# A change to a kernel

A Trainium2 kernel in raw Bass. Each change is traced through the code before it is run; then its result is given, and at the end why.

## The inputs

From the reference program:

~~~python
D_MODEL = 1024
BATCH = 1
SEQ = 2048
DEPTH = 1
DEC_BATCH = 1
DEC_SEQ = 512
PAST_LEN = 128
GRID_W = 64
ATT_HEADS = 8
ATT_HEAD_DIM = 64
D_ATT = ATT_HEADS * ATT_HEAD_DIM
WIN_ROWS = 8
WIN_COLS = 16
SSM_HEADS = 8
SSM_HEAD_DIM = 64
D_SSM = SSM_HEADS * SSM_HEAD_DIM
SSM_GROUPS = 2
D_STATE = 128
D_CONV = 5
CHUNK = 128
D_MIX = D_ATT + D_SSM
CONV_CH = D_SSM + 2 * SSM_GROUPS * D_STATE
D_IN_PROJ = 3 * D_ATT + D_SSM + CONV_CH + 2 * SSM_HEADS
D_FF = ((8 * D_MODEL + 3 * 256 - 1) // (3 * 256)) * 256
EPS = 1e-6
kernel_name = 'hymba_natten_ssd_encoder'
_drawn_inputs = setup_inputs
def setup_inputs(seed: int = 0) -> dict:
    key = jax.random.key(seed)
    ks = jax.random.split(key, 24)
    f32 = jnp.float32
    L = DEPTH
    def nrm(k, shape, scale):
        return jax.random.normal(k, shape, f32) * scale
    def gain(k, shape):
        return 1.0 + 0.05 * jax.random.normal(k, shape, f32)
    def dt_bias(k):
        u = jax.random.uniform(k, (L, SSM_HEADS), f32)
        dt = jnp.exp(u * (math.log(0.1) - math.log(0.001)) + math.log(0.001))
        return dt + jnp.log(-jnp.expm1(-dt))
    return {
        'x_prompt': jax.random.normal(ks[0], (BATCH, SEQ, D_MODEL), f32),
        'x_sample': jax.random.normal(ks[1], (DEC_BATCH, DEC_SEQ, D_MODEL), f32),
        'norm1_w': gain(ks[2], (L, D_MODEL)),
        'w_in': nrm(ks[3], (L, D_MODEL, D_IN_PROJ), D_MODEL ** -0.5),
        'q_norm_w': gain(ks[4], (L, ATT_HEAD_DIM)),
        'k_norm_w': gain(ks[5], (L, ATT_HEAD_DIM)),
        'rpb': nrm(ks[6], (L, ATT_HEADS, 2 * WIN_ROWS - 1, 2 * WIN_COLS - 1), 0.1),
        'conv_w': nrm(ks[7], (L, D_CONV, CONV_CH), D_CONV ** -0.5),
        'conv_b': nrm(ks[8], (L, CONV_CH), 0.01),
        'dt_bias_f': dt_bias(ks[9]),
        'dt_bias_b': dt_bias(ks[10]),
        'A_log_f': jnp.log(jax.random.uniform(ks[11], (L, SSM_HEADS), f32, 1.0, 16.0)),
        'A_log_b': jnp.log(jax.random.uniform(ks[12], (L, SSM_HEADS), f32, 1.0, 16.0)),
        'D_skip': gain(ks[13], (L, SSM_HEADS)),
        'ssm_norm_w': gain(ks[14], (L, D_SSM)),
        'w_out': nrm(ks[15], (L, D_MIX, D_MODEL), D_MIX ** -0.5),
        'norm2_w': gain(ks[16], (L, D_MODEL)),
        'w_gate': nrm(ks[17], (L, D_MODEL, D_FF), D_MODEL ** -0.5),
        'w_up': nrm(ks[18], (L, D_MODEL, D_FF), D_MODEL ** -0.5),
        'w_down': nrm(ks[19], (L, D_FF, D_MODEL), D_FF ** -0.5),
    }
def setup_inputs(seed=0):
    import zlib
    import numpy as np
    out = dict(_drawn_inputs(seed))
    spreads = {}
    factors = {'q_norm_w': 8.0, 'k_norm_w': 8.0, 'rpb': 6.425, 'conv_b': 6.035, 'D_skip': 6.128}
    for name, (base, spread) in spreads.items():
        noise = np.random.default_rng([zlib.crc32(name.encode()), seed]).standard_normal(out[name].shape)
        drawn = base * np.exp(spread * noise) if base else spread * noise
        out[name] = __import__('jax').numpy.asarray(drawn.astype(out[name].dtype))
    for name, factor in factors.items():
        out[name] = (out[name] * factor).astype(out[name].dtype)
    return out
~~~

## The kernel

This version passes the check below. Parts that the changes do not touch are left out, as marked.

~~~python
from contextlib import ExitStack, contextmanager
import concourse.bass as bass
from concourse import mybir
ALU = mybir.AluOpType
ACT = mybir.ActivationFunctionType
AX_X = mybir.AxisListType.X
F32 = mybir.dt.float32
F32R = mybir.dt.float32r
BF16 = mybir.dt.bfloat16
P = 128
D_MODEL = 1024
D_FF = 2816
TB = 512
SEQ, DEC_SEQ = 2048, 512
T = SEQ + DEC_SEQ
# ... lines 16 to 18 left out
TT = TB // P
HEADS = 8
HEAD = 64
D_ATT = HEADS * HEAD
D_SSM = HEADS * HEAD
# ... lines 24 to 29 left out
GRID_W = 64
# ... lines 31 to 38 left out
    def sem(name):
        held.append(nc.alloc_semaphore(prefix + name))
        return held[-1]
# ... lines 42 to 48 left out
def in_proj_phase(nc, x, w_in, cols, qk_w, ident_dram, q_s, k_s, v_s, z_s, dtT, xbcT, xcT):
# ... lines 50 to 58 left out
    with ExitStack() as ctx:
        def sb(name, shape, dt=F32):
            return ctx.enter_context(nc.sbuf_tensor("i_" + name, shape, dt))
        sem = ctx.enter_context(phase_semaphores(nc, "i_"))
        def some(name, n):
            return [sem(f"{name}{i}") for i in range(n)]
        ident = sb("ident", [P, P])
        par_cols = sb("cols", [P, KD, 8])
        qk_rows = sb("qk_rows", [P, 2, HEAD])
        q_gain = sb("q_gain", [P, HEAD])
# ... lines 69 to 96 left out
        const_loaded = sem("const_loaded")
# ... lines 98 to 149 left out
        def _(sp):
            w_src = w_in.rearrange("(k p) c -> p k c", p=P)
            x_src = x.rearrange("(t p) d -> p t d", p=P)
            sp.dma_start(ident[:], ident_dram).then_inc(const_loaded, 16)
            sp.dma_start(par_cols[:], cols).then_inc(const_loaded, 16)
            sp.dma_start(qk_rows[:], qk_w).then_inc(const_loaded, 16)
# ... lines 156 to 183 left out
            sp.dma_start(dt_raw[:], w_src[:, :, LAST:LAST + P]).then_inc(const_loaded, 16)
# ... lines 185 to 194 left out
            def store(tb, s, conv):
# ... lines 196 to 201 left out
                if s == 3:
                    sp.wait_ge(const_loaded, 16 * 4)
# ... lines 204 to 237 left out
        def _(act):
            def split_slot(tb, s):
# ... lines 240 to 245 left out
                act.copy(w_hi[:, par], raw[:, par]).then_inc(slot_hi_done[par], 1)
# ... lines 247 to 256 left out
            def h_high(tb, u):
                tok = slice(u * P, (u + 1) * P)
                act.wait_ge(h_f_done, TT * tb + u + 1)
                act.copy(h_hi[:, :, tok], h_f[:, :, tok]).then_inc(h_hi_done, 1)
# ... lines 261 to 277 left out
            def head_rstd(tb, s, u):
                m = tb * 2 + (s - 9) // 2
                act.wait_ge(ss_done[u], m + 1)
                act.activation(ss_ln[:, u], ss[:, u], ACT.Ln, scale=1.0 / HEAD, bias=eps[:]).then_inc(ln_done[u], 1)
                act.wait_ge(ln_done[u], m + 1)
                act.activation(rstd[:, u], ss_ln[:, u], ACT.Exp, scale=-0.5).then_inc(rstd_done[u], 1)
            def token_block(tb, more, conv):
                for s in range(SLOTS):
                    if s + 1 < SLOTS or more:
                        split_slot(tb, s + 1)
                    if s < 4:
                        for ft in (2 * s, 2 * s + 1):
# ... lines 290 to 292 left out
                            act.copy(ev[:, u], acc[:, u]).then_inc(ev_ready[u], 1)
                    if s == 3:
                        act.wait_ge(dt_ready, tb + 1)
                        act.wait_ge(dt_stored, 16 * tb)
                        act.copy(dt_ev[96:P], ps_dt[96:P]).then_inc(dt_ev_ready, 1)
# ... lines 298 to 319 left out
            act.wait_ge(const_loaded, 16 * 4)
            act.copy(dt_hi[:], dt_raw[:]).then_inc(dt_hi_done, 1)
# ... lines 322 to 333 left out
        def _(dve):
            def split_slot(tb, s):
                par, n = s % 2, tb * (SLOTS // 2) + s // 2
                dve.wait_ge(slot_hi_done[par], n + 1)
                dve.tensor_tensor(w_lo[:, par], raw[:, par], w_hi[:, par].bitcast(F32), ALU.subtract) \
# ... lines 339 to 343 left out
            def gain_h(tb, u):
                dve.wait_ge(h_turned, TT * tb + u + 1)
                dve.wait_ge(h_lo_done, TT * tb)
                dve.tensor_tensor(h_f[:, :, u * P:(u + 1) * P], ps_turn[:],
                                  par_cols[:, :, 0:1].broadcast_to([P, KD, P]), ALU.mult).then_inc(h_f_done, 1)
# ... lines 349 to 362 left out
            def head_scale(tb, s, u):
# ... lines 364 to 368 left out
                dve.tensor_tensor(ev[:, u].rearrange("p (h d) -> p h d", h=HEADS),
                                  acc[:, u].rearrange("p (h d) -> p h d", h=HEADS),
                                  rstd[:, u].unsqueeze(2).broadcast_to([P, HEADS, HEAD]), ALU.mult) \
# ... lines 372 to 399 left out
            dve.wait_ge(const_loaded, 16 * 4)
            dve.scalar_tensor_tensor(q_gain[:], qk_rows[:, 0], HEAD ** -0.5, qk_rows[:, 1], ALU.mult, ALU.mult) \
# ... lines 402 to 408 left out
            dve.tensor_tensor(dt_lo[:], dt_raw[:], dt_hi[:].bitcast(F32), ALU.subtract).then_inc(dt_lo_done, 1)
# ... lines 410 to 413 left out
        def _(pool):
            def h_low(tb, u):
                tok = slice(u * P, (u + 1) * P)
                pool.wait_ge(h_hi_done, TT * tb + u + 1)
                pool.tensor_tensor(h_lo[:, :, tok], h_f[:, :, tok], h_hi[:, :, tok].bitcast(F32), ALU.subtract) \
                    .then_inc(h_lo_done, 1)
            def token_block(tb, more, conv):
                for u in range(TT):
                    pool.wait_ge(q_scaled[u], tb + 1)
                    view = ev[:, u].rearrange("p (h d) -> p h d", h=HEADS)
                    pool.tensor_tensor(view, view, q_gain[:].unsqueeze(1).broadcast_to([P, HEADS, HEAD]), ALU.mult) \
# ... lines 425 to 438 left out
        def _(pe):
            def turn(tb, u):
                pe.wait_ge(xn_done, TT * tb + u + 1)
                pe.wait_ge(h_f_done, TT * tb + u)
                for k in range(KD):
                    last = pe.transpose(ps_turn[:, k], x_t[:, u, k * P:(k + 1) * P], ident[:])
                last.then_inc(h_turned, 1)
            def token_block(tb, more, conv):
                pe.wait_ge(h_lo_done, TT * (tb + 1))
                for s in range(SLOTS):
                    par = s % 2
                    pe.wait_ge(slot_lo_done[par], tb * (SLOTS // 2) + s // 2 + 1)
                    if s < 4:
                        hi = w_hi[:, par].rearrange("p (k c) -> p k c", k=KD)
                        lo = w_lo[:, par].rearrange("p (k c) -> p k c", k=KD)
                        for half in range(2):
                            ft = 2 * s + half
                            u, c = ft % 4, slice(half * P, (half + 1) * P)
# ... lines 457 to 468 left out
                    if s >= 4:
# ... lines 470 to 472 left out
                        for u in range(TT):
                            tok = slice(u * P, (u + 1) * P)
                            if kh == 0:
                                pe.wait_ge(ev_ready[u], tb * USES + USE[s])
                            for k in range(KH):
                                last = split_products(pe, acc[:, u], h_hi[:, kh * KH + k, tok], h_lo[:, kh * KH + k, tok],
                                                      hi[:, k], lo[:, k], kh + k == 0, kh * KH + k == KD - 1)
                            if kh == 1:
                                last.then_inc(acc_ready[u], 1)
                            if s == 11 and u == 1 and more:
                                turn(tb + 1, 3)
                        if kh == 0:
                            last.then_inc(half_done, 1)
                    if s in (8, 9, 10) and more:
                        turn(tb + 1, s - 8)
            pe.wait_ge(const_loaded, 16 * 4)
            for u in range(TT):
                turn(0, u)
            blocks(pe, token_block)
def attention_phase(nc, q_s, k_s, v_s, bias_pad, copies, masks, ident_dram, mixT):
    NT = 20
    COLT = 4
    BANDS = NT // COLT
    NTOK = T // P
    FIRST = [0, 1, 3, 5, 8]
    COUNT = [3, 4, 4, 3, 2]
    BIAS_ROW = [4, 0, 0, 0, 4]
    COL = [0, 8, 24, 32]
    BIAS_COL = [16, 8, 8, 0]
    ROWS = T // GRID_W
    KG = ROWS // 4
    LAG_TURN, LAG_PV = 2, 3
    GROUP_AT = {0: 0, 3: 1, 7: 2, 11: 3, 15: 4}
    MASK0, MASKS = HEAD, 48
    BR, BC = 16, 48
    with ExitStack() as ctx:
        def sb(name, shape, dt=F32):
            return ctx.enter_context(nc.sbuf_tensor("a_" + name, shape, dt))
        sem = ctx.enter_context(phase_semaphores(nc, "a_"))
        def some(name, n):
            return [sem(f"{name}{i}") for i in range(n)]
        ident = sb("ident", [P, P])
        mask_raw = sb("mask_raw", [P, 2, T])
        qa = [sb(f"qa{i}", [P, T], F32R) for i in range(2)]
        qb = [sb(f"qb{i}", [P, T], F32R) for i in range(2)]
        ka = [sb(f"ka{i}", [P, T], F32R) for i in range(2)]
        kb = [sb(f"kb{i}", [P, T], F32R) for i in range(2)]
# ... lines 520 to 527 stand in the diff
        top = sb("top", [P, 4])
        neg_top = sb("neg_top", [P, 4])
        total = sb("total", [P, 4])
        inv = sb("inv", [P, 4])
        outT = sb("outT", [P, T])
        ps_s = [ctx.enter_context(nc.psum_tensor(f"a_ps_s{i}", [P, TB], F32)) for i in range(2)]
        ps_p = [ctx.enter_context(nc.psum_tensor(f"a_ps_p{i}", [P, TT, P], F32)) for i in range(2)]
        ps_q = ctx.enter_context(nc.psum_tensor("a_ps_q", [P, TT, P], F32))
        ps_ka = ctx.enter_context(nc.psum_tensor("a_ps_ka", [P, TT, P], F32))
        ps_kb = ctx.enter_context(nc.psum_tensor("a_ps_kb", [P, TT, P], F32))
# ... lines 538 to 543 stand in the diff
        bias_loaded = some("bias_loaded", 2)
        hi_made = sem("hi_made")
        st_made = sem("st_made")
        st_step = sem("st_step")
        q_turned = sem("q_turned")
        k_turned = sem("k_turned")
        qa_out = sem("qa_out")
        qb_out = sem("qb_out")
        ka_out = sem("ka_out")
        kb_out = sem("kb_out")
        scored = sem("scored")
        score_seen = sem("score_seen")
        topped = sem("topped")
        biased = sem("biased")
        exped = sem("exped")
        inverted = sem("inverted")
        scaled = sem("scaled")
        p_turned = sem("p_turned")
        p_out = sem("p_out")
        weighed = sem("weighed")
        o_out = sem("o_out")
        o_stored = some("o_stored", BANDS)
        def wait(eng, s, n):
            if not isinstance(n, int) or n > 0:
                eng.wait_ge(s, n)
        def pairs(eng, body):
            body(0, True, False)
# ... lines 571 to 576 stand in the diff
            return (head[0], 1) if head[1] == 0 else (head[0] + 1, 0)
        def behind(head, a, lag, first):
            if a >= lag:
                return head, a - lag
            if first and head[1] == 0:
                return None
            return ((head[0], 0) if head[1] == 1 else (head[0] - 1, 1)), a - lag + NT
# ... lines 584 to 591 stand in the diff
            skewed = copies[BIAS_SKEW:BIAS_SKEW + 16 * (PITCH - 1)].rearrange("(j x) -> j x", j=16)
            def load_qk(head):
                d = bass.ds(number(head) * HEAD, HEAD)
                sp.dma_start(q_raw[:, head[1]], q_src[:, :, d]).then_inc(qk_loaded[head[1]], 16)
                sp.dma_start(k_raw[:, head[1]], k_src[:, :, d]).then_inc(qk_loaded[head[1]], 16)
            def load_bias(head):
                for i in range(8):
                    at = bass.ds(number(head) * (PR * PC) + (7 - i) * PC, BR * PC)
                    src = skewed[:, at].rearrange("j (r c) -> j r c", c=PC)[:, :, 0:BC]
                    sp.dma_start(bias[16 * i:16 * i + 16, head[1]], src).then_inc(bias_loaded[head[1]], 16)
            def load_v(head):
                d = bass.ds(number(head) * HEAD, HEAD)
                for c in range(COLT):
# ... lines 605 to 613 stand in the diff
            load_bias((0, 0))
            load_bias((0, 1))
            load_v((0, 1))
            with sp.Fori(0, HEADS // 2 - 1) as i:
                for par in range(2):
                    head = (i, par)
                    sp.wait_ge(st_made, BANDS * (number(head) + 1))
                    load_qk((i + 1, par))
                    sp.wait_ge(topped, NT * (number(head) + 1))
                    load_bias((i + 1, par))
                    sp.wait_ge(weighed, NT * (number(head) + 1))
                    load_v((i + 1, par))
        @block.gpsimd
        def _(pool):
# ... lines 628 to 638 stand in the diff
                    head = (i, par)
                    ahead = not (last and par == 1)
                    for a in range(NT):
                        if ahead and a in GROUP_AT:
                            split_low(following(head), GROUP_AT[a])
            for g in range(BANDS):
                split_low((0, 0), g)
            pairs(pool, pair)
            for b in range(BANDS):
                pool.wait_ge(o_stored[b], 16 * HEADS // 2)
        @block.vector
        def _(dve):
            def out_q(head, g):
                n, cols = BANDS * number(head) + g, slice(g * TB, (g + 1) * TB)
                wait(dve, scored, NT * (number(head) - 1))
                dve.wait_ge(q_turned, n + 1)
                dve.tensor_copy(qa[head[1]][:, cols].rearrange("p (t i j) -> p t i j", t=COLT, i=8),
                                ps_q[:].rearrange("p t c -> p (t c)").rearrange("p (i t j) -> p t i j", i=8, t=COLT)) \
                   .then_inc(qa_out, 1)
            def out_k_low(head, g):
                n, cols = BANDS * number(head) + g, slice(g * TB, (g + 1) * TB)
                wait(dve, scored, NT * (number(head) - 1))
                dve.wait_ge(k_turned, n + 1)
                dve.tensor_copy(kb[head[1]][0:HEAD, cols], ps_kb[0:HEAD].rearrange("p t c -> p (t c)")) \
                   .then_inc(kb_out, 1)
            def add_bias(head, a):
                G, b, c = NT * number(head) + a, a // COLT, a % COLT
                rows = COUNT[b] * 4
                n = COUNT[b] * P
                if a == 0:
                    dve.wait_ge(bias_loaded[head[1]], 16 * 8 * (head[0] + 1))
                dve.wait_ge(scored, G + 1)
                wait(dve, p_turned, G - 3)
                dve.sem_inc(score_seen, 1)
                dve.tensor_tensor_reduce(
                    prob[:, a % 4, 0:n].rearrange("p (r c) -> p r c", c=32),
                    ps_s[a % 2][:, 0:n].rearrange("p (r c) -> p r c", c=32),
                    bias[:, head[1], BIAS_ROW[b]:BIAS_ROW[b] + rows, BIAS_COL[c]:BIAS_COL[c] + 32],
                    1.0, LOWEST, ALU.add, ALU.max, top[:, a % 4:a % 4 + 1]).then_inc(topped, 1)
            def negate(head, a):
                G = NT * number(head) + a
                dve.wait_ge(topped, G + 1)
                dve.tensor_scalar(neg_top[:, a % 4:a % 4 + 1], top[:, a % 4:a % 4 + 1], -1.0, None, ALU.mult) \
                   .then_inc(biased, 1)
            def invert(head, a):
                G = NT * number(head) + a
                dve.wait_ge(exped, G + 1)
                dve.reciprocal(inv[:, a % 4:a % 4 + 1], total[:, a % 4:a % 4 + 1]).then_inc(inverted, 1)
            def scale(head, a):
                G, n = NT * number(head) + a, COUNT[a // COLT] * P
                dve.wait_ge(inverted, G + 1)
                dve.tensor_scalar(prob[:, a % 4, 0:n], prob[:, a % 4, 0:n], inv[:, a % 4:a % 4 + 1], None, ALU.mult) \
                   .then_inc(scaled, 1)
            def out_band(head, b):
                lo = HEAD * head[1]
                dve.wait_ge(weighed, NT * number(head) + COLT * (b + 1))
                if head[1] == 0:
                    wait(dve, o_stored[b], 16 * head[0])
                dst = outT[lo:lo + HEAD, b * TB:(b + 1) * TB].rearrange("p (i t j) -> p t i j", i=8, t=COLT)
                src = ps_o[lo:lo + HEAD].rearrange("p t (i j) -> p t i j", i=8)
                dve.tensor_copy(dst, src).then_inc(o_out, 1)
            def pair(i, first, last):
                for par in range(2):
                    head = (i, par)
                    ahead = not (last and par == 1)
                    for a in range(NT):
                        add_bias(head, a)
                        negate(head, a)
                        late = behind(head, a, 1, first)
                        if late:
                            invert(*late)
                            scale(*late)
                        if ahead and a - 3 in GROUP_AT:
                            out_q(following(head), GROUP_AT[a - 3])
                        if ahead and a - 4 in GROUP_AT:
                            out_k_low(following(head), GROUP_AT[a - 4])
# ... lines 715 to 728 stand in the diff
            scale(end, NT - 1)
            out_band(end, BANDS - 1)
        @block.scalar
        def _(act):
            def split_high(head, g):
                n, par = BANDS * number(head) + g, head[1]
# ... lines 735 to 743 stand in the diff
                act.wait_ge(qa_out, n + 1)
                act.copy(qb[head[1]][0:HEAD, cols], qa[head[1]][0:HEAD, cols].bitcast(F32)).then_inc(qb_out, 1)
            def out_k(head, g):
                n, cols = BANDS * number(head) + g, slice(g * TB, (g + 1) * TB)
                wait(act, scored, NT * (number(head) - 1))
                act.wait_ge(k_turned, n + 1)
                act.copy(ka[head[1]][:, cols], ps_ka[:].rearrange("p t c -> p (t c)")).then_inc(ka_out, 1)
            def exp(head, a):
                G, n = NT * number(head) + a, COUNT[a // COLT] * P
                act.wait_ge(biased, G + 1)
                wait(act, inverted, G - 3)
                act.activation(prob[:, a % 4, 0:n], prob[:, a % 4, 0:n], ACT.Exp, bias=neg_top[:, a % 4:a % 4 + 1],
                               accum_out=total[:, a % 4:a % 4 + 1]).then_inc(exped, 1)
            def out_p(head, a):
                G, n = NT * number(head) + a, COUNT[a // COLT]
                act.wait_ge(p_turned, G + 1)
                wait(act, weighed, G - 1)
                act.copy(probT[:, a % 2, 0:n], ps_p[a % 2][:, 0:n]).then_inc(p_out, 1)
            def store(head, b):
                act.wait_ge(o_out, BANDS * number(head) + b + 1)
                act.dma_start(mixT[bass.ds(head[0] * P, P), b * TB:(b + 1) * TB], outT[:, b * TB:(b + 1) * TB]) \
                   .then_inc(o_stored[b], 16)
            def pair(i, first, last):
                for par in range(2):
                    head = (i, par)
                    ahead = not (last and par == 1)
                    for a in range(NT):
                        if ahead and a in GROUP_AT:
                            split_high(following(head), GROUP_AT[a])
                        late = behind(head, a, LAG_TURN, first)
                        if late:
                            out_p(*late)
                        exp(head, a)
                        if ahead and a - 4 in GROUP_AT:
                            out_q_high(following(head), GROUP_AT[a - 4])
                            out_k(following(head), GROUP_AT[a - 4])
                        late = behind(head, a, LAG_PV + 2, first)
# ... lines 781 to 790 stand in the diff
            for a in range(NT - LAG_TURN, NT):
                out_p(end, a)
            store(end, BANDS - 2)
            store(end, BANDS - 1)
        @block.tensor
        def _(pe):
            def turn_q(head, g):
                n = BANDS * number(head) + g
# ... lines 799 to 817 stand in the diff
                rows = slice(4 * FIRST[b], 4 * (FIRST[b] + COUNT[b]))
                cols = slice(COL[c], COL[c] + 32)
                def queries(x, k):
                    return x[par][0:k, a * P:(a + 1) * P]
                def keys(x, k):
                    return x[par][0:k].rearrange("p (r c) -> p r c", c=GRID_W)[:, rows, cols]
                out = ps_s[a % 2][:, 0:COUNT[b] * P].rearrange("p (r c) -> p r c", c=32)
                pe.matmul(out, queries(qa, P), keys(ka, P), start=True, stop=False)
                pe.matmul(out, queries(qb, MASK0 + MASKS), keys(kb, MASK0 + MASKS), start=False, stop=True) \
                  .then_inc(scored, 1)
            def turn_p(head, a):
                G = NT * number(head) + a
                pe.wait_ge(scaled, G + 1)
                wait(pe, p_out, G - 1)
                for j in range(COUNT[a // COLT]):
                    last = pe.transpose(ps_p[a % 2][:, j], prob[:, a % 4, j * P:(j + 1) * P], ident[:])
                last.then_inc(p_turned, 1)
            def weigh(head, a):
                G, b, c, par = NT * number(head) + a, a // COLT, a % COLT, head[1]
                if a == 0:
                    pe.wait_ge(v_loaded[par], 16 * 16 * (head[0] + 1))
                if c == 0:
                    wait(pe, o_out, BANDS * number(head) + b)
                pe.wait_ge(p_out, G + 1)
                for j in range(COUNT[b]):
                    last = pe.matmul(ps_o[HEAD * par:HEAD * (par + 1), c], v[:, par, c * KG + FIRST[b] + j],
                                     probT[:, a % 2, j], start=j == 0, stop=j == COUNT[b] - 1)
                last.then_inc(weighed, 1)
            def pair(i, first, last):
                for par in range(2):
                    head = (i, par)
                    ahead = not (last and par == 1)
                    for a in range(NT):
                        scores(head, a)
                        late = behind(head, a, LAG_PV, first)
                        if late:
                            weigh(*late)
                        late = behind(head, a, LAG_TURN, first)
                        if late:
                            turn_p(*late)
                        if ahead and a - 2 in GROUP_AT:
# ... lines 859 to 866 stand in the diff
            pairs(pe, pair)
            end = (HEADS // 2 - 1, 1)
            weigh(end, NT - LAG_PV)
            for a in range(NT - LAG_TURN, NT):
                turn_p(end, a)
                weigh(end, a)
def ssd_phase(nc, xcT, dtT, z_s, head_rows, norm_cols, tri, tri_masks, ident_dram, ident_bf_dram, mixT):
    NCH = T // P
    PAIRS = NCH // 2
    LAST, FIRST = SEQ // P - 1, SEQ // P
    H2 = 2 * HEADS
    GH = HEADS // GROUPS
    GW = GH * HEAD
    A_, NB, E_, DT, CD, W_ = (H2 * i for i in range(6))
    KX, KB = D_SSM // P, GROUPS
    with ExitStack() as ctx:
        def sb(name, shape, dt=F32):
            return ctx.enter_context(nc.sbuf_tensor("s_" + name, shape, dt))
        sem = ctx.enter_context(phase_semaphores(nc, "s_"))
        def two(name):
            return [sem(name + "0"), sem(name + "1")]
        ident = sb("ident", [P, P])
        ident_bf = sb("ident_bf", [P, P], BF16)
        upper = sb("upper", [P, 3, P])
        masks = sb("masks", [P, 2, P], BF16)
        rows = sb("rows", [P, 3, H2])
        gain = sb("gain", [P, KX])
        eps = sb("eps", [P, 1])
        tab = sb("tab", [P, NCH, 6 * H2])
        x_tok = sb("x_tok", [P, NCH, D_SSM])
        s_f = sb("s_f", [P, NCH, D_SSM])
        h_b = sb("h_b", [P, NCH + 1, D_SSM])
        h_f = sb("h_f", [P, 2, D_SSM])
        def heads(x):
            return x.rearrange("p (h d) -> p h d", d=HEAD)
        def by_head(x, n=HEAD):
            return x.unsqueeze(2).broadcast_to([P, x.shape[1], n])
        const_loaded = sem("const_loaded")
        with ExitStack() as ctx1:
            def sb1(name, shape, dt=F32):
                return ctx1.enter_context(nc.sbuf_tensor("s1_" + name, shape, dt))
            def ps1(name, shape):
                return ctx1.enter_context(nc.psum_tensor("s1_" + name, shape, F32))
            dt_t = sb1("dt_t", [H2, T])
            neg_a = sb1("neg_a", [P, H2])
            tmp = [sb1(f"tmp{i}", [P, NCH, H2]) for i in range(6)]
            xc = sb1("xc", [P, 2, KX + KB, P])
            tab_c = sb1("tab_c", [P, 2, 2 * H2])
            b_tok = sb1("b_tok", [P, 2, KB * P])
            xw = sb1("xw", [P, 2, 2, D_SSM])
# ... lines 917 to 955 left out
            with nc.Block() as block:
                @block.sync
                def _(sp):
                    sp.dma_start(ident[:], ident_dram).then_inc(const_loaded, 16)
                    sp.dma_start(ident_bf[:], ident_bf_dram).then_inc(const_loaded, 16)
                    sp.dma_start(upper[:], tri).then_inc(const_loaded, 16)
                    sp.dma_start(masks[:], tri_masks).then_inc(const_loaded, 16)
                    sp.dma_start(rows[:], head_rows).then_inc(const_loaded, 16)
                    sp.dma_start(gain[:], norm_cols).then_inc(const_loaded, 16)
                    sp.dma_start(dt_t[:], dtT).then_inc(dt_loaded, 16)
                    src = xcT.rearrange("(k p) t -> p k t", p=P)
                    with sp.Fori(0, PAIRS) as i:
                        c = sp.snap(NCH - 1 - 2 * i)
                        for par in range(2):
                            sp.wait_ge(const_loaded, 16 * 6)
# ... lines 971 to 974 left out
                def _(dve):
# ... lines 976 to 986 left out
                    def by_chunk(x):
                        return x.unsqueeze(1).broadcast_to([P, NCH, H2])
                    link(dve.memset(eps[:], EPS))
                    dve.wait_ge(const_loaded, 16 * 6)
                    dve.wait_ge(dt_turned, 1)
                    link(dve.tensor_tensor(u, sums(ps_x[0]), by_chunk(rows[:, 0]), ALU.add))
# ... lines 993 to 1013 left out
                    link(dve.tensor_tensor(half(u, 1), half(v, 1), half(px, 1), ALU.subtract))
                    link(dve.tensor_tensor(half(s, 0), half(v, 0), half(pf, 0), ALU.subtract))
# ... lines 1016 to 1042 left out
                def _(act):
                    u, na, s, z, p, v = (t[:] for t in tmp)
                    act.wait_ge(const_loaded, 16 * 6)
                    act.activation(neg_a[:], rows[:, 1], ACT.Exp).then_inc(exps, 1)
# ... lines 1047 to 1052 left out
                    def out_x(i, par, c):
                        act.wait_ge(x_turned[par], i + 1)
                        act.copy(flat(x_tok[:, at(c)]), ps_x[par][:].rearrange("p k c -> p (k c)")).then_inc(x_out[par], 1)
                        act.wait_ge(s_ready[par], i)
                        act.copy(b_tok[:, par], ps_b[par][:, 0:KB].rearrange("p k c -> p (k c)")).then_inc(b_out[par], 1)
                    def out_s(i, par, c):
                        act.wait_ge(s_ready[par], i + 1)
                        act.copy(flat(s_f[:, at(c)]), ps_s[par][0][:]).then_inc(s_out[par], 1)
# ... lines 1061 to 1073 left out
                def _(pe):
                    pe.wait_ge(const_loaded, 16 * 6)
                    pe.wait_ge(dt_loaded, 16)
                    for c in range(NCH):
                        last = pe.transpose(sums(ps_x[0])[:, c], dt_t[:, c * P:(c + 1) * P], ident[0:H2, 0:H2])
# ... lines 1079 to 1084 left out
                    def turn(i, par, c):
# ... lines 1086 to 1088 left out
                        for k in range(KX):
                            pe.transpose(ps_x[par][:, k], xc[:, par, k], ident[:])
                        for k in range(KB):
                            last = pe.transpose(ps_b[par][:, k], xc[:, par, KX + k], ident[:])
                        last.then_inc(x_turned[par], 1)
                    def states(i, par, c):
# ... lines 1095 to 1098 left out
                        for d in range(2):
                            for g in range(GROUPS):
                                cols = slice(g * GW, (g + 1) * GW)
# ... lines 1102 to 1105 left out
        with ExitStack() as ctx2:
            def sb2(name, shape, dt=F32):
                return ctx2.enter_context(nc.sbuf_tensor("s2_" + name, shape, dt))
            def ps2(name, shape):
                return ctx2.enter_context(nc.psum_tensor("s2_" + name, shape, F32))
# ... lines 1111 to 1177 left out
            with nc.Block() as block:
# ... lines 1179 to 1205 left out
                def _(dve):
# ... lines 1207 to 1214 left out
                    def mix(i, par, q):
                        dve.wait_ge(e_done[q], chunk(i, par) + 1)
                        dve.wait_ge(cb_out[par], i + 1)
                        dve.tensor_tensor(decay[:, par, q], decay[:, par, q],
                                          cb[:, par, q // 2].unsqueeze(1).broadcast_to([P, GH, P]), ALU.mult) \
# ... lines 1220 to 1242 left out
                    def norm(i, par):
                        dve.wait_ge(rstd_done[par], i + 1)
                        for g in range(GROUPS):
                            c = slice(g * GW, (g + 1) * GW)
                            dve.tensor_scalar(g_t[:, par, c], g_t[:, par, c], rstd[:, par, g:g + 1], None, ALU.mult) \
                               .then_inc(normed[par], 1)
                    def out_turned(i, par):
                        dve.wait_ge(t_ready, chunk(i, par) + 1)
                        dve.wait_ge(g_stored[par], 16 * i)
                        dve.tensor_tensor(gT[:, par], ps_t[:], gain[:].unsqueeze(2).broadcast_to([P, KX, P]), ALU.mult) \
# ... lines 1253 to 1271 left out
                def _(pool):
# ... lines 1273 to 1278 left out
                    def mix(i, par, q):
                        pool.wait_ge(e_done[q], chunk(i, par) + 1)
                        pool.wait_ge(cb_out[par], i + 1)
                        pool.tensor_tensor(decay[:, par, q], decay[:, par, q],
                                           cb[:, par, q // 2].unsqueeze(1).broadcast_to([P, GH, P]), ALU.mult) \
                            .then_inc(m_done[q], 1)
                    def step(now, after, before):
# ... lines 1286 to 1290 left out
                        pool.wait_ge(const_loaded, 16 * 6)
                        pool.wait_ge(y_sum[par], i)
                        pool.tensor_tensor(heads(skip[:, par]), heads(flat2(x_tok[:, bass.ds(c, 1)])),
                                           by_head(rows[:, 2, 0:HEADS]), ALU.mult).then_inc(skip_x[par], 1)
# ... lines 1295 to 1306 left out
                def _(act):
                    def decays(i, par):
# ... lines 1309 to 1311 left out
                        act.copy(cb[:, par], ps_cb[:, 0:GROUPS]).then_inc(cb_out[par], 1)
# ... lines 1313 to 1338 left out
                def _(pe):
# ... lines 1340 to 1346 left out
                    def prefixes(i, par, q):
# ... lines 1348 to 1351 left out
                        pe.matmul(ps_r[q % 2][:], ident_bf[:], masks[:, d].unsqueeze(1).broadcast_to([P, GH, P]),
                                  start=True, stop=False)
                        for h in range(GH):
                            at = A_ + d * HEADS + g * GH + h
                            last = pe.matmul(ps_r[q % 2][:, h], tab_c[:, par, at:at + 1].broadcast_to([P, P]), upper[:, d],
                                             start=False, stop=h == GH - 1)
                        last.then_inc(r_ready[q], 1)
                    def diagonal(i, par, g):
# ... lines 1360 to 1366 left out
                        for h in range(GH):
                            cols = slice((g * GH + h) * HEAD, (g * GH + h + 1) * HEAD)
# ... lines 1369 to 1373 left out
                    def across(i, par):
# ... lines 1375 to 1377 left out
                        for g in range(GROUPS):
                            cols = slice(g * GW, (g + 1) * GW)
                            pe.matmul(ps_off[0][:, cols], bc[:, par, KB + g], h_f[:, par, cols], start=True, stop=True)
                        for g in range(GROUPS):
                            cols = slice(g * GW, (g + 1) * GW)
# ... lines 1383 to 1385 left out
                    def turn(i, par):
# ... lines 1387 to 1389 left out
                        for k in range(KX):
                            last = pe.transpose(ps_t[:, k], g_t[:, par, k * P:(k + 1) * P], ident[:])
# ... lines 1392 to 1411 left out
def out_proj_phase(nc, mixT, w_out, x, norm_w, ident_dram, x1, h2T):
    PAIRS = T // P // 2
    BANKS = D_MODEL // TB
    with ExitStack() as ctx:
        def sb(name, shape, dt=F32):
            return ctx.enter_context(nc.sbuf_tensor("o_" + name, shape, dt))
        sem = ctx.enter_context(phase_semaphores(nc, "o_"))
        def two(name):
            return [sem(name + "0"), sem(name + "1")]
        ident = sb("ident", [P, P])
# ... lines 1422 to 1439 left out
        const_loaded = sem("const_loaded")
# ... lines 1441 to 1470 left out
        def _(sp):
# ... lines 1472 to 1482 left out
            sp.dma_start(ident[:], ident_dram).then_inc(const_loaded, 16)
            sp.dma_start(gain[:], norm_w).then_inc(const_loaded, 16)
# ... lines 1485 to 1489 left out
        def _(act):
            def split(i, par):
                act.wait_ge(mix_loaded[par], 16 * (i + 1))
                act.wait_ge(acc_ready[par], i)
                act.copy(mix_hi[:, par], mix[:, par]).then_inc(mix_hi_done[par], 1)
# ... lines 1495 to 1512 left out
            for k in range(KD):
                act.wait_ge(w_loaded[k], 16)
                act.copy(w_hi[:, k], w_raw[:, k]).then_inc(w_hi_done, 1)
            steps(act, step)
        @block.vector
        def _(dve):
            def split(i, par):
                dve.wait_ge(mix_hi_done[par], i + 1)
                dve.tensor_tensor(mix_lo[:, par], mix[:, par], mix_hi[:, par].bitcast(F32), ALU.subtract) \
                   .then_inc(mix_lo_done[par], 1)
            def add_x(i, par):
# ... lines 1524 to 1526 left out
                for b in range(BANKS):
                    c = slice(b * TB, (b + 1) * TB)
# ... lines 1529 to 1534 left out
            def out_turned(i, par):
                dve.wait_ge(turned[par], i + 1)
                dve.wait_ge(h2_stored[par], 16 * i)
                dve.tensor_tensor(h2[:, par], ps_turn[par][:], gain[:].unsqueeze(2).broadcast_to([P, KD, P]), ALU.mult) \
# ... lines 1539 to 1548 left out
            for k in range(KD):
                dve.wait_ge(w_hi_done, k + 1)
                dve.tensor_tensor(w_lo[:, k], w_raw[:, k], w_hi[:, k].bitcast(F32), ALU.subtract).then_inc(w_lo_done, 1)
            dve.wait_ge(const_loaded, 32)
# ... lines 1553 to 1573 left out
        def _(pe):
            def products(i, par):
                pe.wait_ge(mix_lo_done[par], i + 1)
                pe.wait_ge(x1_made[par], BANKS * i)
                for k in range(KD):
                    if isinstance(i, int) and i == par == 0:
                        pe.wait_ge(w_lo_done, k + 1)
                    for b in range(BANKS):
                        c = slice(b * TB, (b + 1) * TB)
# ... lines 1583 to 1585 left out
            def turn(i, par):
                pe.wait_ge(xn_done[par], i + 1)
                pe.wait_ge(h2_made[par], i)
                for k in range(KD):
                    last = pe.transpose(ps_turn[par][:, k], xn[:, par, k * P:(k + 1) * P], ident[:])
# ... lines 1591 to 1595 left out
            pe.wait_ge(const_loaded, 32)
            steps(pe, step)
            turn(PAIRS - 1, 1)
def ffn_phase(nc, h2T, x1, w_gate, w_up, w_down, ident_dram, y):
# ... lines 1600 to 1603 left out
    with ExitStack() as ctx:
        def sb(name, shape, dt=F32):
            return ctx.enter_context(nc.sbuf_tensor("f_" + name, shape, dt))
        sem = ctx.enter_context(phase_semaphores(nc, "f_"))
        def two(name):
            return [sem(name + "0"), sem(name + "1")]
        ident = sb("ident", [P, P])
# ... lines 1611 to 1653 left out
        def _(sp):
            sp.dma_start(ident[:], ident_dram).then_inc(id_loaded, 16)
# ... lines 1656 to 1701 left out
        def _(act):
            def split_slot(n, par, size):
                act.wait_ge(slot_loaded[par], 32 * (n + 1))
                act.wait_ge(slot_done[par], n)
                act.copy(w_hi[:, par, 0:size], raw[:, par, 0:size]).then_inc(slot_hi_done[par], 1)
            def split_h(tb, k, behind):
                act.wait_ge(h_loaded, 16 * (tb + 1))
                act.wait_ge(slot_done[1], behind)
                act.copy(h_hi[:, k], h_raw[:, k]).then_inc(h_hi_done, 1)
# ... lines 1711 to 1715 left out
            def out_tile(tb, d, par, q, more):
# ... lines 1717 to 1720 left out
                act.copy(yT[:, par], ps_down[:, par]).then_inc(yT_done[par], 1)
# ... lines 1722 to 1749 left out
        def _(dve):
            def split_slot(n, par, size):
                dve.wait_ge(slot_hi_done[par], n + 1)
                dve.tensor_tensor(w_lo[:, par, 0:size], raw[:, par, 0:size], w_hi[:, par, 0:size].bitcast(F32),
                                  ALU.subtract).then_inc(slot_lo_done[par], 1)
            def split_h(tb, k):
                dve.wait_ge(h_hi_done, KD * tb + k + 1)
                dve.tensor_tensor(h_lo[:, k], h_raw[:, k], h_hi[:, k].bitcast(F32), ALU.subtract) \
# ... lines 1758 to 1802 left out
        def _(pool):
            with pool.Fori(0, NTB) as tb:
                with pool.Fori(0, PAIRS) as i:
                    for par in range(2):
# ... lines 1807 to 1812 left out
                        pool.tensor_tensor(hid_lo[:, f], hid[:, par:par + 1], hid_hi[:, f].bitcast(F32),
                                           ALU.subtract).then_inc(hid_lo_done[par], 1)
        @block.tensor
        def _(pe):
# ... lines 1817 to 1825 left out
            def turn(par, q, behind):
                pe.wait_ge(yT_done[par], q + 1)
                pe.wait_ge(y_added[1 - par], behind)
                for t in range(TT):
                    last = pe.transpose(ps_turn[:, t], yT[:, par, t * P:(t + 1) * P], ident[:])
# ... lines 1831 to 1864 left out
def build(nc, x, w_in, rpb, w_out, w_gate, w_up, w_down, cols, qk_rows, head_rows, ssm_gain, norm2, ident, ident_bf,
          tri, tri_masks, masks, y):
# ... lines 1867 to 1876 left out
    in_proj_phase(nc, x, w_in, cols, qk_rows, ident, q_s, k_s, v_s, z_s, dtT, xbcT, xcT)
    attention_phase(nc, q_s, k_s, v_s, rpb, copies, masks, ident, mixT)
    ssd_phase(nc, xcT, dtT, z_s, head_rows, ssm_gain, tri, tri_masks, ident, ident_bf, mixT)
    out_proj_phase(nc, mixT, w_out, x, norm2, ident, x1, h2T)
    ffn_phase(nc, h2T, x1, w_gate, w_up, w_down, ident, y)
# ... lines 1882 to 1889 left out
def neighbourhoods(np):
    token = np.arange(T)
    row, col = token // GRID_W, token % GRID_W
    rows = SEQ // GRID_W
    first_row = np.where(row < rows, np.clip(row - WIN_ROWS // 2, 0, rows - WIN_ROWS), rows)
# ... lines 1895 to 1904 left out
def kernel(**inputs):
# ... lines 1906 to 1920 left out
    arrays = dict(
# ... lines 1922 to 1924 left out
        cols=cols, qk_rows=np.broadcast_to(qk, (P,) + qk.shape), head_rows=np.broadcast_to(heads, (P,) + heads.shape),
        ssm_gain=by_partition(np, weights["ssm_norm_w"], D_SSM // P), norm2=by_partition(np, weights["norm2_w"], KD),
        ident=np.eye(P, dtype=np.float32), ident_bf=np.eye(P).astype(mybir.dt.np(BF16)),
        tri=ones, tri_masks=tri_masks, masks=neighbourhoods(np))
# ... lines 1929 to 1936 left out
~~~

## The check

Each version is built for the chip and then run in the instruction-level simulator with its race detector on. The run must end, and the outputs must be finite and agree with the reference within bounds. A version can fail by a data race, a semaphore race, a deadlock, NaN or inf, wrong values, a read of memory that it has not written, or a refusal by the build. The simulator fills memory that was never written with NaN and refuses most reads of bytes that still belong to an earlier tile.

## Change 1, to the kernel above

~~~diff
--- before.py
+++ after.py
@@ -520,8 +520,8 @@
         v = sb("v", [P, 2, COLT * KG, HEAD])
         q_raw = sb("q_raw", [P, 2, NTOK, HEAD])
         k_raw = sb("k_raw", [P, 2, NTOK, HEAD])
-        q_st = sb("q_st", [P, TT, 2, HEAD], F32R)
-        k_st = sb("k_st", [P, TT, 3, HEAD], F32R)
+        q_st = sb("q_st", [P, 2, TT, 2, HEAD], F32R)
+        k_st = sb("k_st", [P, 2, TT, 3, HEAD], F32R)
         bias = sb("bias", [P, 2, BR, BC])
         prob = sb("prob", [P, 4, TB])
         probT = sb("probT", [P, 2, TT, P])
@@ -538,6 +538,7 @@
         ps_o = ctx.enter_context(nc.psum_tensor("a_ps_o", [P, COLT, P], F32))
         const_loaded = sem("const_loaded")
         copied = sem("copied")
+        masks_loaded = sem("masks_loaded")
         masks_set = sem("masks_set")
         qk_loaded = some("qk_loaded", 2)
         v_loaded = some("v_loaded", 2)
@@ -571,6 +572,8 @@
             with eng.Fori(1, HEADS // 2 - 1) as i:
                 body(i, False, False)
             body(HEADS // 2 - 1, False, True)
+        def st(head, g):
+            return (head[1] + g) % 2
         def number(head):
             return 2 * head[0] + head[1]
         def following(head):
@@ -584,8 +587,6 @@
         block = ctx.enter_context(nc.Block())
         @block.sync
         def _(sp):
-            sp.dma_start(ident[:], ident_dram).then_inc(const_loaded, 16)
-            sp.dma_start(mask_raw[MASK0:MASK0 + MASKS], masks).then_inc(const_loaded, 16)
             q_src = q_s.rearrange("(t p) d -> p t d", p=P)
             k_src = k_s.rearrange("(t p) d -> p t d", p=P)
             v_src = v_s.rearrange("(m r c) d -> r c m d", r=4, c=GRID_W)
@@ -605,9 +606,11 @@
                     for r in range(4):
                         sp.dma_start(v[32 * r:32 * r + 32, head[1], c * KG:(c + 1) * KG],
                                      v_src[r, COL[c]:COL[c] + 32, :, d]).then_inc(v_loaded[head[1]], 16)
+            load_qk((0, 0))
+            sp.dma_start(ident[:], ident_dram).then_inc(const_loaded, 16)
             for j in range(16):
                 sp.dma_start(copies[j * PITCH:j * PITCH + HEADS * PR * PC], bias_pad).then_inc(copied, 16)
-            load_qk((0, 0))
+            sp.dma_start(mask_raw[MASK0:MASK0 + MASKS], masks).then_inc(masks_loaded, 16)
             load_qk((0, 1))
             load_v((0, 0))
             sp.wait_ge(copied, 16 * 16)
@@ -628,11 +631,12 @@
             def split_low(head, g):
                 n, par = BANDS * number(head) + g, head[1]
                 tiles = slice(g * TT, (g + 1) * TT)
+                b = st(head, g)
                 pool.wait_ge(hi_made, 2 * n + 2)
-                pool.tensor_tensor(q_st[:, :, 1], q_raw[:, par, tiles], q_st[:, :, 0].bitcast(F32), ALU.subtract) \
+                pool.tensor_tensor(q_st[:, b, :, 1], q_raw[:, par, tiles], q_st[:, b, :, 0].bitcast(F32), ALU.subtract) \
                     .then_inc(st_step, 1)
                 pool.wait_ge(st_step, n + 1)
-                pool.tensor_tensor(k_st[:, :, 2], k_raw[:, par, tiles], k_st[:, :, 0].bitcast(F32), ALU.subtract) \
+                pool.tensor_tensor(k_st[:, b, :, 2], k_raw[:, par, tiles], k_st[:, b, :, 0].bitcast(F32), ALU.subtract) \
                     .then_inc(st_made, 1)
             def pair(i, first, last):
                 for par in range(2):
@@ -715,14 +719,14 @@
                         late = behind(head, a, LAG_PV, first)
                         if late and late[1] % COLT == COLT - 1:
                             out_band(late[0], late[1] // COLT)
-            dve.wait_ge(const_loaded, 32)
-            rows = slice(MASK0, MASK0 + MASKS)
-            for i in range(2):
-                dve.tensor_copy(qb[i][rows], mask_raw[rows, 0]).then_inc(masks_set, 1)
-                dve.tensor_copy(kb[i][rows], mask_raw[rows, 1]).then_inc(masks_set, 1)
             for g in range(BANDS):
                 out_q((0, 0), g)
                 out_k_low((0, 0), g)
+                if g >= BANDS - 2:
+                    i, rows = g - (BANDS - 2), slice(MASK0, MASK0 + MASKS)
+                    dve.wait_ge(masks_loaded, 16)
+                    dve.tensor_copy(qb[i][rows], mask_raw[rows, 0]).then_inc(masks_set, 1)
+                    dve.tensor_copy(kb[i][rows], mask_raw[rows, 1]).then_inc(masks_set, 1)
             pairs(dve, pair)
             end = (HEADS // 2 - 1, 1)
             invert(end, NT - 1)
@@ -735,9 +739,10 @@
                 tiles = slice(g * TT, (g + 1) * TT)
                 if g == 0:
                     act.wait_ge(qk_loaded[par], 32 * (head[0] + 1))
-                wait(act, k_turned, n)
-                act.copy(q_st[:, :, 0], q_raw[:, par, tiles]).then_inc(hi_made, 1)
-                act.copy(k_st[:, :, 0:2], k_raw[:, par, tiles].unsqueeze(2).broadcast_to([P, TT, 2, HEAD])) \
+                b = st(head, g)
+                wait(act, k_turned, n - 1)
+                act.copy(q_st[:, b, :, 0], q_raw[:, par, tiles]).then_inc(hi_made, 1)
+                act.copy(k_st[:, b, :, 0:2], k_raw[:, par, tiles].unsqueeze(2).broadcast_to([P, TT, 2, HEAD])) \
                    .then_inc(hi_made, 1)
             def out_q_high(head, g):
                 n, cols = BANDS * number(head) + g, slice(g * TB, (g + 1) * TB)
@@ -781,10 +786,11 @@
                         if late and late[0][1] == 1 and late[1] % COLT == COLT - 1:
                             store(late[0], late[1] // COLT)
             split_high((0, 0), 0)
+            split_high((0, 0), 1)
             for g in range(BANDS):
                 out_k((0, 0), g)
-                if g + 1 < BANDS:
-                    split_high((0, 0), g + 1)
+                if g + 2 < BANDS:
+                    split_high((0, 0), g + 2)
                 out_q_high((0, 0), g)
             pairs(act, pair)
             end = (HEADS // 2 - 1, 1)
@@ -799,19 +805,20 @@
                 pe.wait_ge(st_made, n + 1)
                 wait(pe, qa_out, n)
                 for t in range(TT):
-                    last = pe.transpose(ps_q[:, t], q_st[:, t].rearrange("p s d -> p (s d)").bitcast(F32), ident[:])
+                    last = pe.transpose(ps_q[:, t], q_st[:, st(head, g), t].rearrange("p s d -> p (s d)").bitcast(F32), ident[:])
                 last.then_inc(q_turned, 1)
             def turn_k(head, g):
                 n = BANDS * number(head) + g
                 wait(pe, ka_out, n)
                 wait(pe, kb_out, n)
                 for t in range(TT):
-                    pe.transpose(ps_ka[:, t], k_st[:, t, 0:2].rearrange("p s d -> p (s d)").bitcast(F32), ident[:])
-                    last = pe.transpose(ps_kb[0:HEAD, t], k_st[:, t, 2].bitcast(F32), ident[:])
+                    pe.transpose(ps_ka[:, t], k_st[:, st(head, g), t, 0:2].rearrange("p s d -> p (s d)").bitcast(F32), ident[:])
+                    last = pe.transpose(ps_kb[0:HEAD, t], k_st[:, st(head, g), t, 2].bitcast(F32), ident[:])
                 last.then_inc(k_turned, 1)
             def scores(head, a):
                 G, b, c, par = NT * number(head) + a, a // COLT, a % COLT, head[1]
                 if a == 0:
+                    pe.wait_ge(masks_set, 2 * (par + 1))
                     for s in (qa_out, qb_out, ka_out, kb_out):
                         pe.wait_ge(s, BANDS * (number(head) + 1))
                 wait(pe, topped, G - 1)
@@ -859,8 +866,7 @@
                             turn_q(following(head), GROUP_AT[a - 2])
                         if ahead and a - 3 in GROUP_AT:
                             turn_k(following(head), GROUP_AT[a - 3])
-            pe.wait_ge(const_loaded, 32)
-            pe.wait_ge(masks_set, 4)
+            pe.wait_ge(const_loaded, 16)
             for g in range(BANDS):
                 turn_q((0, 0), g)
                 turn_k((0, 0), g)
~~~

### Trace

1. The hunks, in order.
- Storage: `q_st` becomes `[P, 2, TT, 2, HEAD]` and `k_st` becomes `[P, 2, TT, 3, HEAD]`, both F32R.
- Semaphores: `masks_loaded` is added.
- Helper: `st(head, g) = (head[1] + g) % 2`.
- SP: the ident and mask DMAs leave the top. The order is now `load_qk((0, 0))`, ident, 16 copies, masks on `masks_loaded`, `load_qk((0, 1))`.
- Pool: `split_low` indexes slot `b`.
- DVE: the mask copies move from before the prologue into its trips g = 3 and 4.
- ACT `split_high`: slot `b`, and the wait becomes `k_turned, n - 1`.
- ACT prologue: two splits first, then `g + 2`.
- PE: slot index in `turn_q` and `turn_k`, `masks_set` wait in `scores`, start wait `const_loaded, 16` and no `masks_set, 4`.

2. Space. Per partition: ident 512, mask_raw 20480, qa/qb/ka/kb 8 × 10240 = 81920, v 2·40·64·4 = 20480, q_raw and k_raw 20480, q_st 4096, k_st 6144, bias 6144, prob 8192, probT 4096, four small tiles 64, outT 10240. The sum is 182848 bytes, with growth of 5120. The Trainium skill's SBUF page gives about 208 KiB (212992 bytes) usable. It fits, even with small padding of the tiny tiles. PSUM is untouched.

3. Does the slot function alternate across a head boundary? n = 5·number + g, and number = 2·head[0] + par. Parity of n is (number + g) mod 2 = (par + g) mod 2, which is `st`. Head (0,0): groups 0..4 use slots 0,1,0,1,0. Head (0,1): n = 5..9 use 1,0,1,0,1. Head (1,0): n = 10 uses 0. So the slot is always n mod 2, because BANDS is odd. It also stays a Python integer when `head[0]` is a loop register.

4. Can ACT overwrite a slot still being read? Slot n%2 was last used by group n-2. `wait(act, k_turned, n - 1)` means groups 0..n-2 have had `turn_k`. PE runs `turn_q(n-2)` before `turn_k(n-2)`: in the prologue by adjacent calls, in the pair at a-2 then a-3. The skill's TensorE page states that matmuls complete in program order, so `k_turned` also covers the reads of `q_st`. n = 0 and 1: the wait is skipped, and both slots are fresh. n = 2: needs `k_turned` 1. n = 5 (first of head 1, slot 1): needs 4, and group 3 was the last in slot 1. n = 39: needs 38, and group 37 used slot 1. Each is exact.

5. Can Pool write a slot too early? It waits `hi_made, 2 * n + 2`; ACT adds two per group in order. Running ahead makes `hi_made` 4 before Pool's group 0, which needs 2; the threshold still names ACT's second copy of group n. Those copies followed the `k_turned, n - 1` wait, so Pool inherits the release. Pool's high-part reads at `q_st[:, b, :, 0]` and `k_st[:, b, :, 0]` need ACT not to have refilled the slot for n+2. That refill needs `k_turned` n+1, which needs `turn_k(n)` after `st_made` n+1, which Pool signals after both subtractions thanks to the `st_step` wait. Closed.

6. Does PE read complete data? `turn_q` waits `st_made, n + 1`, and `turn_k` follows it for the same group. `st_made` n+1 comes after both ACT copies and the q low part. The slices `k_st[:, slot, t, 0:2]` give [P, 2, 64], flattened to 128 columns, and component 2 gives 64 columns; same shapes as before. Writer shapes are [P, 4, 64] and [P, 4, 2, 64], matching the raw slices. The removed first dimension is an index on the free side, so dim 0 stays the partition dimension.

7. Prologue for deadlock. ACT splits 0 and 1 with no turn wait. Pool makes `st_made` 1 then 2. PE, after ident, turns group 0: `q_turned` 1, `k_turned` 1. DVE does `out_q` and `out_k_low`; ACT `out_k(0)` waits `k_turned` 1, then `split_high` 2 needs the same 1. PE group 1 needs `qa_out`, `ka_out`, `kb_out` 1, all available. g = 2: `out_k(2)` needs `k_turned` 3, then split 4 needs 3. At g = 3 and 4, no split remains. All five groups are split once: 0, 1, then 2, 3, 4.

8. Steady loop for deadlock. At a = 0, ACT splits n = 5 needing `k_turned` 4, already 5 after the prologue. At a = 3 ACT splits group 6 needing 5, although `turn_k` of group 5 is also placed at a = 3. At a = 7 group 7 needs 6, issued by PE at a = 3 of this head; at a = 15, group 9 needs 8, issued at PE a = 10. The ACT wait is weaker than the earlier one by one, so no new edge can close a cycle.

9. Raw buffers. SP reloads `q_raw[par]` after `st_made` 5·(number + 1). Pool's final subtraction of that head signals it, after its own q read and after ACT's reads through `hi_made`. `qk_loaded` is awaited at g = 0 with 32·(head[0]+1), both DMAs in full; splits 0 and 1 follow that one wait. Moving `load_qk((0, 0))` first changes no count.

10. Constants. `const_loaded` now receives only ident's 16, and its only printed attention wait is PE's 16, before the first transpose. Is any wait for 32 left in this phase? Both were removed. `masks_loaded` has one DMA, and DVE waits for 16, the full increment. SP issues it with no prior wait, so DVE's pause at g = 3 ends. PE group 4 may wait on DVE meanwhile, without feeding back to SP.

11. Who writes the mask rows before scores read them? g = 3 gives i = 0: `qb[0]`, `kb[0]`, `masks_set` 2. g = 4 gives i = 1: `masks_set` 4. `scores(head, 0)` waits 2 for par 0 and 4 for par 1. Order of the four increments is DVE's FIFO, so 2 means the first two copies. Inside the loop the constants stay satisfied and nothing decrements them. Both occur before DVE enters `pairs`.

12. Do the moved copies collide with anything? They write partitions 64..111; ACT's `qb` copy and DVE's `kb` copy write 0:64 only. `qa` and `ka` are other tensors. PE reads `qb` and `kb` only in scores, rows 0..111, after both `qb_out`/`kb_out` and `masks_set`. Neighbours on DVE, `out_k_low` before and `out_q` after, share no bytes. The names `i`, `rows`, `b` are local and do not leak into the helpers that have their own.

13. PSUM. `ps_q` is still released by `qa_out, n`, and `ps_ka`/`ps_kb` by `ka_out` and `kb_out`. Earlier splits do not let PE bypass those. The 16 copies still use `copied`, awaited at 256 before bias loads, and the mask DMA does not add to it.

14. Weighing. No fault was found. The riskiest access is ACT refilling an `q_st`/`k_st` slot while PE may be turning the other group; `wait(act, k_turned, n - 1)` with slot n mod 2 closes it, together with PE's in-order completion. The split mask readiness is closed by `masks_set, 2 * (par + 1)`. The forecast is a pass.

Verdict before the run: it passes the check (chance of passing: 95 in 100).

### Result

The version passed the check.

## Why change 1 passed

A near version failed with a data race:

~~~text
RaceCondition: Serialization hazard (Pool instruction with Q7 core 4 reading SBUF partitions 64-79 then Pool instruction with Q7 core 0 reading SBUF partitions 64-79): the earlier instruction is Pool instruction #59 and engine Pool is only synchronized with Pool instructions through #58 when the current instruction issues; two Q7 cores both reading, or both writing, the same 16 SBUF partitions at the same time can corrupt data and hang the Pool engine (seen on trn2 hardware). Make the Pool engine wait for the earlier instruction's completion before it issues the current one.
Earlier instruction:
[cut]
~~~

From that version to this one:

~~~diff
--- before.py
+++ after.py
@@ -648,9 +648,4 @@
             for g in range(BANDS):
                 split_low((0, 0), g)
-            pool.wait_ge(masks_loaded, 16)
-            rows = slice(MASK0, MASK0 + MASKS)
-            for i in range(2):
-                pool.tensor_copy(qb[i][rows], mask_raw[rows, 0]).then_inc(masks_set, 1)
-                pool.tensor_copy(kb[i][rows], mask_raw[rows, 1]).then_inc(masks_set, 1)
             pairs(pool, pair)
             for b in range(BANDS):
@@ -728,4 +723,9 @@
                 out_q((0, 0), g)
                 out_k_low((0, 0), g)
+                if g >= BANDS - 2:
+                    i, rows = g - (BANDS - 2), slice(MASK0, MASK0 + MASKS)
+                    dve.wait_ge(masks_loaded, 16)
+                    dve.tensor_copy(qb[i][rows], mask_raw[rows, 0]).then_inc(masks_set, 1)
+                    dve.tensor_copy(kb[i][rows], mask_raw[rows, 1]).then_inc(masks_set, 1)
             pairs(dve, pair)
             end = (HEADS // 2 - 1, 1)
@@ -819,4 +819,5 @@
                 G, b, c, par = NT * number(head) + a, a // COLT, a % COLT, head[1]
                 if a == 0:
+                    pe.wait_ge(masks_set, 2 * (par + 1))
                     for s in (qa_out, qb_out, ka_out, kb_out):
                         pe.wait_ge(s, BANDS * (number(head) + 1))
@@ -870,5 +871,4 @@
                 turn_q((0, 0), g)
                 turn_k((0, 0), g)
-            pe.wait_ge(masks_set, 4)
             pairs(pe, pair)
             end = (HEADS // 2 - 1, 1)
~~~

The place most easily broken is the engine and start partition of the mask copies. They read `mask_raw[rows, ...]` with `rows = slice(MASK0, MASK0 + MASKS)`, partitions 64 to 111. The near version issued them as `pool.tensor_copy` straight after `split_low((0, 0), g)`, whose operands start at partition 0.

Pool's cores are counted from the start partition of the operand, a settled fact that the message bears out. Core 4 therefore serves partitions 64-79 in the subtraction and core 0 serves them in the copy. `pool.wait_ge(masks_loaded, 16)` waits for a DMA, not for the earlier Pool instruction. The message says Pool is synchronized only through #58 while the earlier instruction is #59. The pair is likely the last `k_st` subtraction and the first mask copy.

The deciding rule, from the message, is that two Q7 cores must not both read the same 16 partitions at once. Here the copies are `dve.tensor_copy`, which has no Q7 cores, and the printed Pool computes of the attention phase all start at partition 0.

The doubled staging holds too. Slot `(head[1] + g) % 2` equals n mod 2 because `BANDS` is 5, and `wait(act, k_turned, n - 1)` covers group n - 2, the slot's last user.

The trace in hindsight. The forecast was right. One detail of step 10 is false: the turns of PE group 4 need from DVE only `qa_out` and `kb_out` 4, which DVE signals before its pause at g = 3, so it is `scores((0, 0), 0)` with its waits for 5 that may wait on DVE. The step's conclusion stands, since SP waits for nothing before the mask DMA. Steps 3 to 5 decided the staging buffers: group 39 needs `k_turned` 38, which covers group 37. Steps 11 and 12 closed the moved copies on DVE. The recount of step 2 gives 182848 bytes and growth of 5120.

A gap remains: no step asked how Pool's cores map to partitions, the fault of the near version. The remaining attention subtractions start at partition 0, so that mapping stays the same, but the trace did not say so. The result settles the deadlock doubts of steps 7 and 8 in the simulator; a chip is not run. No step leaned on a left-out line.

To carry over. When small copies on a partition slice are moved between engines, check on Pool whether neighbouring instructions have operands starting at different partitions with no wait on the earlier one's completion, since different Q7 cores may then touch the same 16 partitions.
